# A change to a kernel

A Trainium2 kernel in raw Bass. Each change is traced through the code before it is run; then its result is given, and at the end why.

## The inputs

From the reference program:

~~~python
D_MODEL = 1024
BATCH = 1
SEQ = 256
DEPTH = 1
MEM_TOKENS = 256
EPS = 1e-6
MLA_HEADS = 8
MLA_NOPE = 64
MLA_ROPE = 32
MLA_V = 64
MLA_Q_RANK = 256
MLA_KV_RANK = 128
ROPE_BASE = 10000.0
Q_BLOCK = 128
HY_WIDTH = D_MODEL - MLA_HEADS * MLA_V
HY_ORDER = 2
HY_DIRS = 2
HY_BANDS = 16
HY_EMB = 1 + 2 * HY_BANDS
HY_FFN = 64
HY_TARGET = 1e-2
HY_FAST_PCT = 0.3
HY_SLOW_PCT = 1.5
OFF_Q = 0
OFF_KV = OFF_Q + MLA_Q_RANK
OFF_KR = OFF_KV + MLA_KV_RANK
OFF_HY = OFF_KR + MLA_ROPE
IN_COLS = OFF_HY + 3 * HY_WIDTH
MEM_HEADS = 4
MEM_HEAD_DIM = D_MODEL // MEM_HEADS
N_GROUPS = 4
EXPERTS_PER_GROUP = 8
TOP_K_IN_GROUP = 2
D_EXPERT = 256
D_MIX = D_MODEL
D_LRU = D_MIX // 2
D_ATTN = D_MIX - D_LRU
N_LRU_BLOCKS = 8
LRU_BLOCK = D_LRU // N_LRU_BLOCKS
CONV_WIDTH = 4
LRU_C = 8.0
N_HEADS = 8
HEAD_DIM = D_ATTN // N_HEADS
MOBA_BLOCK = 256
MOBA_TOPK = 3
Q_CHUNK = 32
REL_BUCKETS = 32
REL_MAX_DIST = 128
N_EXPERTS = N_GROUPS * EXPERTS_PER_GROUP
EXPERT_TOPK = 2
MOE_ROWS = 128
N_MOD = 6
def setup_inputs(seed=0):
    out = dict(first_inputs(seed))
    for name, value in second_inputs(seed + 1).items():
        if name != "x":
            out[name + "_2"] = value
    return out
def setup_inputs(seed=0):
    import zlib
    import numpy as np
    out = dict(_drawn_inputs(seed))
    spreads = {}
    factors = {'q_norm_g': 2.975,
     'hy_freq': 5.737,
     'attn_out_g': 3.166,
     'hy_out_g': 2.954,
     'cross_norm_g': 8.0,
     'mem_norm_g': 5.685,
     'ffn_norm_g': 3.702,
     'b_route_group': 7.656,
     'b_route_expert': 4.25,
     'final_norm_g': 20.798,
     'b_ada_2': 3.617,
     'conv_b_2': 8.0,
     'w_gate_a_2': 3.259,
     'b_gate_a_2': 64.0,
     'b_gate_x_2': 23.312,
     'rel_bias_2': 2.814,
     'norm_lru_g_2': 94.589,
     'norm_attn_g_2': 79.118,
     'ln1_b_2': 2.69,
     'b_router_group_2': 38.42,
     'b_router_expert_2': 60.756,
     'ln2_b_2': 2.76}
    for name, (base, spread) in spreads.items():
        noise = np.random.default_rng([zlib.crc32(name.encode()), seed]).standard_normal(out[name].shape)
        drawn = base * np.exp(spread * noise) if base else spread * noise
        out[name] = __import__('jax').numpy.asarray(drawn.astype(out[name].dtype))
    for name, factor in factors.items():
        out[name] = (out[name] * factor).astype(out[name].dtype)
    return out
~~~

## The kernel

This version passes the check below. Parts that the changes do not touch are left out, as marked.

~~~python
import itertools
from contextlib import ExitStack
import concourse.bass as bass
import numpy as np
from concourse import mybir
F32 = mybir.dt.float32
F32R = mybir.dt.float32r
I32 = mybir.dt.int32
ALU = mybir.AluOpType
ACT = mybir.ActivationFunctionType
AXX = mybir.AxisListType.X
P = 128
S = 256
D = 1024
KD = D // P
TT = S // P
H1, NOPE, ROPE, VD = 8, 64, 32, 64
# ... lines 18 to 29 left out
SORTED = NPAIR + PAD
NX = {b: NPAIR // w for b, w in WIN.items()}
XSTART, XEXPERT, XCOUNT, XRANK = NE, NE + 16, NE + 32, NE + 40
RING = 4
SLOT = 3 * KD * FE
# ... lines 35 to 50 left out
COL_AT, _n = {}, 0
for _name, _w in COLS:
    COL_AT[_name] = _n
    _n += _w
NCOL = _n
TABS = [("ident", P), ("stack", PAD), ("ones", P), ("tri", P), ("iota", NPAIR), ("g99", G), ("e99", EPG),
        ("negt", TT), ("ffold", 4), ("kcos", TT * ROPE), ("ksin", TT * ROPE), ("qtab", S)]
TAB_AT, _n = {}, 0
for _name, _w in TABS:
    TAB_AT[_name] = _n
    _n += _w
NTAB = _n
def _tables():
# ... lines 64 to 114 left out
    z = np.concatenate([(pos / S)[:, None], np.cos(za), -np.sin(za)], 1).T
    feat = np.zeros((P, S), f)
    feat[:EMB] = z[:, np.concatenate([p, [P], np.arange(S - 1, P, -1)])]
    n = np.arange(2 * S) - (S - 1)
    exact = BUCKETS // 2
    large = exact + (np.log(np.maximum(n, 1).astype(f) / f(exact)) / f(np.log(MAX_DIST / exact))
                     * f(BUCKETS - exact)).astype(np.int32)
    bucket = np.where(n < 0, BUCKETS, np.where(n < exact, n, np.minimum(large, BUCKETS - 1)))
    onehot = np.zeros((P, 2 * S), f)
    onehot[bucket, np.arange(2 * S)] = 1
# ... lines 125 to 133 stand in the diff
RUNG = [NE - 2, NE - 1]
MOE_AT = [UNITS1, UNITS1 + RUNG[0] + len(UNITS2)]
PLACE.update({n: UNITS1 + RUNG[0] + i for i, (n, _) in enumerate(UNITS2)})
GU = 2 * KD * FE
FEAT = S + 2 * FFN
STAGES = [("f1", 1, (1,)), ("hT", 4, (6, 7, 2, 4)), ("lat", 2, (3, 0)), ("f2", 1, (5,)), ("f3_0", 4, (1, 6, 7, 2)),
          ("f3_1", 4, (4, 3, 0, 5)), ("hy0", 2, (1, 6)), ("sp0", 5, (7, 2, 4, 3, 0)), ("sp1", 5, (2, 5, 3, 0, 7)),
          ("hy1", 2, (4, 5)), ("hyT0", 2, (1, 6)), ("latT", 2, (7, 0)), ("ada0", 1, (1,)), ("hy2", 2), ("hyT1", 2),
# ... lines 142 to 161 stand in the diff
STAGES += _moe_stages(1)
STAGES += [("ada10", 1, (1,))]
STAGES += [("uT", 4, (3, 4, 5, 6)), ("xl", 2, (7, 0)), ("adac11", 1, (2,)), ("aq", 2, (3, 4)),
           ("ga", 2, (5, 6)), ("gx", 2, (7, 0)), ("ak", 2, (1, 2)), ("g1r", 2, (3, 4))]
STAGES += [("yl", 2, (6, 7)), ("av", 2, (4, 5)), ("as0", 1, (0,)), ("as1", 1, (1,))]
for _h in range(H1):
    STAGES += [(f"aT{_h}", 1, (2,))] + ([(f"as{_h + 2}", 1, (_h % 2,))] if _h + 2 < H1 else [])
    STAGES += {0: [("lss", 1, (5,))], 1: [("wpa0", 2, (6, 7))], 4: [("wpa1", 2, (6, 7))],
               6: [("wpb0", 1, (1,)), ("wpb1", 2, (4, 5))], 7: [("asa", 1, (0,))]}.get(_h, [])
    STAGES += [(f"ap{_h // 2}", 1, ((3, 4, 5, 3)[_h // 2],))] if _h % 2 == 0 else []
STAGES += [("wpc0", 1, (2,)), ("ass", 1, (0,)), ("g2r", 2, (7, 3))]
STAGES += _moe_stages(2)
PLACE_AT, _n, _used = {}, 0, [0] * 8
BESIDE_ADA = (2, 3, 4, 5, 6, 7, 0)
_cycle = BESIDE_ADA
for _name, _w, *_at in STAGES:
    if _name == "zs1":
        _cycle, _n = tuple(range(8)), _b + 1
    for _j in range(_w):
        _b = _at[0][_j] if _at else _cycle[(_n + _j) % len(_cycle)]
        PLACE_AT[_name, _j] = (_b, _used[_b])
        _used[_b] += 1
    _n += 0 if _at else _w
# ... lines 185 to 194 stand in the diff
SPLIT = ["lat", "hy0", "hy1", "hy2", "mk0", "mk1", "mv0", "mv1", "wo0", "wo1", "mq0", "mq1", "mo0", "mo1",
         "win0", "win2", "win3", "win1", "win4", "wp0", "wp1"]
CHUNKS = KD // 2
PARTS = [(_s, _c) for _s in SPLIT[:-3] for _c in range(CHUNKS)] \
    + [(_s, _c) for _s, _c0 in (("win4", 0), ("wp0", 0), ("win4", 2), ("wp1", 0), ("wp0", 2), ("wp1", 2)) for _c in (_c0, _c0 + 1)]
SQUARES = [("x", 2), ("l", 4), ("m", 2), ("ao", 2), ("z", 2), ("c", 4), ("r", 4), ("f", 4)]
ROOTS = [(_t, 1) for _t in ("x", "lq", "lkv", "m", "ao", "z", "lru")]
MOMENTS = [(0, 1), (3, 0)]
DEVS = [("c", 0), ("c", 1), ("r", 0), ("r", 1), (0, 0), (0, 1), "f", "a", (1, 0), (1, 1), (2, 0), (2, 1), (3, 0), (3, 1)]
# ... lines 204 to 212 left out
def two_blocks(nc, A, out):
    ctx = ExitStack()
    with ctx:
# ... lines 216 to 234 left out
        with ExitStack() as again:
            def twice(name, shape):
                return again.enter_context(nc.sbuf_tensor(name, shape, F32))
            ring = twice("ring", [P, RING, SLOT])
# ... lines 239 to 241 left out
        rounded = {t.name: sb(t.name + "_r", shape, F32R)
                   for t, shape in ((ring, [P, RING, SLOT]), (HTf, [P, KD * S]), (XNf, [P, TT * D]), (arena, [P, AR]))}
        bank = [ctx.enter_context(nc.psum_tensor(f"bank{i}", [P, 512], F32)) for i in range(8)]
        bias_rows = nc.dram_tensor("bias_rows", (H1, 2 * S), F32, kind="Internal").ap()
# ... lines 246 to 259 left out
        def area(at, n):
            assert at + n <= AR
            return arena[:, at:at + n]
# ... lines 263 to 290 left out
        QT, KT = three(HTf[:, :], H1), three(XNf[:, :], H1)
# ... lines 292 to 296 left out
        at = 2 * KD * SORTED
        gu_sb = area(at, 512)
        expert_at = at
# ... lines 300 to 307 left out
        sel = three(area(at + 3584, 1024), TT)
        y_high, y_low, y_gated = area(at + 1024, 512), area(at + 1536, 512), area(KD * SORTED + NPAIR, 512)
        onto = {1: three(area(at + 2560, 512), 2), 2: three(area(KD * SORTED, 512), 2)}
        listed, listed_x = [area(at + 3072 + 64 * q, 64).rearrange("p (e c) -> p e c", c=2) for q in range(2)]
        hb_x = {b: three(area(at + 3456, 2 * w), 2) for b, w in WIN.items()}
        y_last, y_last_low = area(at + 5632, 512), area(at + 6144, 512)
        turn_x, cur = area(at + 3200, 64), three(area(at + 3296, 4), 2)
        ranked = {b: area(at + 4608, 512).rearrange("p (q g s) -> p q g s", q=4, s=w) for b, w in WIN.items()}
        pairs = area(at + 5120, 256).rearrange("p (q e c) -> p q e c", q=4, c=2)
        alpha = area(at + 5376, P)
# ... lines 318 to 320 left out
        oneh, relb, brow = area(at + 5632, 512), area(at + 5504, H1), area(at + 6144, 512)
        turned = area(0, S)
        route_at = at + 6656
# ... lines 324 to 327 left out
        BT = three(area(0, 3072), H1)
# ... lines 329 to 354 left out
        def ready(eng, stage, j=0):
            b, use = place(stage, j)
            eng.wait_ge(sem(f"bank_free{b}"), use + 1)
        def expert_banks(b):
            return [bank[i] for i in EXPERT[b]]
        def slot(i):
            return i % RING
        def arrived(eng, name):
            i = PLACE[name]
            eng.wait_ge(sem(f"slot_full{slot(i)}"), 16 * (i // RING + 1))
            return ring[:, slot(i), :]
        def vacated(sp, i):
# ... lines 367 to 369 left out
            for b, m in enumerate(MOE_AT):
# ... lines 371 to 373 left out
            name = next(n for n, q in PLACE.items() if q == prev)
            if name in ADA_DONE:
                sp.wait_ge(sem("ada_done"), ADA_DONE[name])
                return
            stage, j = LAST[name]
# ... lines 379 to 385 left out
        def part_at(name, c):
            cols = (dict(UNITS + UNITS2)[name]) // KD
            u = ring[:, slot(PLACE[name]), :]
# ... lines 389 to 397 left out
                        got(act, f"wpa{name[2]}", 1)
                    else:
                        act.wait_ge(sem("w_used"), 2 * SPLIT.index(name) + c - 1 - (name == "wp1"))
                if name in ("wp0", "wp1") and c >= 2:
                    act.wait_ge(sem("wp_gated"), 2 * int(name[2]) + c - 1)
                w, h = part_at(name, c)
                nc.scalar.activation(R(h), w, ACT.Copy).then_inc(sem("w_high"), 1)
        def low(dve, name, chunks):
            for c in chunks:
                dve.wait_ge(sem("w_high"), chunks_to(name, c))
# ... lines 408 to 414 stand in the diff
        ssq_o, rstd_o = stat(4), stat(4)
        ssq_c, rstd_c = stat(4), stat(2)
        ssq_r, rstd_r = stat(4), stat(2)
        ssq_f, sum_f, eps_f, dev_f, dev_u, scale_f = [stat(n) for n in (4, 2, 2, 2, 2, 2)]
        nmax, rsum, rinv = three(stat(16), H1), three(stat(16), H1), three(stat(16), H1)
        xmax, xsum, xinv = three(stat(8), XH), three(stat(8), XH), three(stat(8), XH)
        amax, asum, ainv = three(stat(16), H1), three(stat(16), H1), three(stat(16), H1)
        bn_ = [[stat(12) for _ in range(TT)] for _ in range(4)]
        mv_ = [three(stat(4), TT) for _ in range(4)]
# ... lines 424 to 427 left out
        sum_z, half_z, mean_z, ssq_z = [{at: bn_[at[0]][at[1]][:, q:q + 1] for at in MEANS} for q in (9, 8, 10, 11)]
# ... lines 429 to 449 left out
        mk8, tm8, mk8b = [{1: three(x1, NX[1]), 2: three(XNf[:, 512 * q:512 * q + NX[2] * NE], NX[2])}
                          for q, x1 in enumerate((area(KD * SORTED, 512), area(at + 3584, 512), area(at + 4096, 512)))]
        xst, xid, xrk = [{1: area(at + 5632 + q, 16), 2: XNf[:, 1536 + q:1552 + q]} for q in (0, 16, 32)]
# ... lines 453 to 461 left out
        def _(sp):
            def load(i, src, width):
                vacated(sp, i)
                sp.dma_start(ring[:, slot(i), 0:width], src).then_inc(sem(f"slot_full{slot(i)}"), 16)
            def experts(b):
                base = MOE_AT[b]
                w = W_MOE[b]
                if b == 0:
                    sp.wait_ge(sem("skip_z"), TT * ORDER)
                    for j in range(2):
# ... lines 472 to 478 stand in the diff
                first = 3 * RING
                ways = 2 - b
                def beside_ring(n, q):
                    e = RING + n % 2
                    sp.dma_start(outside[n][0][q], three(w[e, :, q * GU // 2:(q + 1) * GU // 2], 4)
                                 ).then_inc(sem(f"outside{n % 2}"), 16)
                def filled(stage, j=0):
                    k, use = place(stage, j)
                    sp.wait_ge(sem(f"bank_full{k}"), use + 1)
# ... lines 488 to 504 left out
                for e in range(RING + ways, first):
# ... lines 506 to 508 left out
                    sp.dma_start(ring[:, slot(base + q), 0:GU], w[e, :, 0:GU]).then_inc(sem(f"slot_full{slot(base + q)}"), 16)
                    sp.wait_ge(sem(f"down_done{b + 1}"), last_user + 1)
                    sp.dma_start(ring[:, slot(base + q), GU:SLOT], w[e, :, GU:SLOT]).then_inc(sem(f"slot_down{q}"), 16)
                with sp.Fori(first, NE - RING + 1, RING) as e0:
                    for r in range(RING):
                        q = (r - ways) % RING
                        s = slot(base + q)
                        src = w[bass.ds(e0 + r, 1)].rearrange("a p f -> p (a f)")
                        sp.wait_ge(sem(f"gu_done{b + 1}"), e0 + (r - RING + 1))
                        sp.dma_start(ring[:, s, 0:GU], src[:, 0:GU]).then_inc(sem(f"slot_full{s}"), 16)
                        sp.wait_ge(sem(f"down_done{b + 1}"), e0 + (r - RING + 1))
                        sp.dma_start(ring[:, s, GU:SLOT], src[:, GU:SLOT]).then_inc(sem(f"slot_down{q}"), 16)
                s = slot(base + 2 - 2 * b)
                sp.wait_ge(sem("routed"), b + 1)
                if b == 1:
# ... lines 524 to 526 left out
                    sp.dma_start(ring[:, slot(base + 3), 0:GU], src[:, 0:GU]).then_inc(sem(f"slot_full{slot(base + 3)}"), 16)
                    sp.wait_ge(sem("down_done2"), NE - RING + 1)
                    sp.dma_start(ring[:, slot(base + 3), GU:SLOT], src[:, GU:SLOT]).then_inc(sem("slot_down3"), 16)
                n = sp.value_load(tabi[0:1, XCOUNT:XCOUNT + 1], min_val=0, max_val=NX[b + 1] - 1)
                sp.wait_ge(sem(f"down_done{b + 1}"), NE - RING + 1 + b)
                with sp.If(n > 0):
                    with sp.Fori(0, n) as j:
                        e = sp.value_load(tabi[0:1, bass.ds(XEXPERT + b + j, 1)], min_val=0, max_val=NE - 1)
                        sp.wait_ge(sem(f"extra_down{b + 1}"), j + 1)
                        sp.dma_start(ring[:, s, :], w[bass.ds(e, 1)].rearrange("a p f -> p (a f)")
                                     ).then_inc(sem(f"extra_w{b + 1}"), 16)
                return n
            at = dict(UNITS)["filt"] - FEAT
# ... lines 540 to 543 left out
            sp.dma_start(ring[:, slot(0), at:at + FEAT], A["filt"][:, at:at + FEAT]).then_inc(sem("feat"), 16)
            load(PLACE["lat"], A["lat"], dict(UNITS)["lat"])
            sp.wait_ge(sem("tab"), 32)
            sp.dma_start(tab[:, P:NTAB], A["tab"][:, P:NTAB]).then_inc(sem("tab"), 16)
            sp.dma_start(ring[:, slot(0), 0:at], A["filt"][:, 0:at]).then_inc(sem(f"slot_full{slot(0)}"), 16)
            sp.dma_start(dft, A["dft"]).then_inc(sem("dft"), 16)
            early = ("hy0", "hy1", "ada0", "mla", "hy2")
            for name, width in [(n, dict(UNITS)[n]) for n in early] + UNITS[2 + len(early):]:
                load(PLACE[name], A[name], width)
# ... lines 553 to 556 left out
            for i, (name, width) in enumerate(UNITS2):
                if slot(MOE_AT[0] + RUNG[0] + i) == slot(MOE_AT[0] + 2) and i < RING:
# ... lines 559 to 568 left out
        def _(pe):
            mm, tr = nc.tensor.matmul, nc.tensor.transpose
            def occupy(stage, j, n, w=ident, x=T("iota")[:, 0:256]):
                b, use = place(stage, j)
                if use:
                    pe.wait_ge(sem(f"bank_free{b}"), use)
                for _ in range(n):
                    mm(bank[b][:, 0:256], w, x, start=True, stop=True)
# ... lines 577 to 615 left out
            def channel_out(stage, units, x, x_low, src):
                for u, name in enumerate(units):
# ... lines 618 to 635 left out
            fw = ring[:, slot(PLACE["filt"]), :]
# ... lines 637 to 639 left out
            occupy("hT", 0, 8, still[:, 0:P], still[:, P:P + 256])
# ... lines 641 to 678 left out
            def z_spectrum(n):
                for j, (m, src) in enumerate(zip(fwd, (zsum, zdiff, zdiff, zsum))):
# ... lines 681 to 683 left out
            def convolve(n):
                pe.wait_ge(sem("dft"), 16)
                pe.wait_ge(sem("product"), TT * (n + 1))
                for j, (m_r, f_r, m_i, f_i) in enumerate(((inv[0], 0, inv[1], 1), (inv[2], 1, inv[3], 0))):
# ... lines 688 to 691 left out
            def ada(i):
                first, end = ADA_SETS[i]
                w = three(arrived(pe, f"ada{i}")[:, 0:4096], KD)
                if i == first:
                    ada_bank[first] = take(pe, f"ada{first}")
                row = 6 - (i - first)
                for k in range(KD):
                    g = 32 * (k % 4)
                    last = mm(ada_bank[first][g:g + 32, :], cm[:, k, row:row + 32], w[:, k, :],
                              start=i == first and k < 4, stop=i == end - 1 and k >= 4)
                if i == end - 1:
                    full(last, f"ada{first}")
                else:
                    last.then_inc(sem("ada_done"), 1)
            def ada_col(i):
                first, end = ADA_SETS[i]
                n = end - first
                ready(pe, f"ada{first}")
                ps = take(pe, f"adac{i}")
                rows = stack.rearrange("p (h i) -> p h i", h=2)[:, :, 0:n] if n > 1 else ones[:, 0:1]
                w = 2 * n if n > 1 else 1
                for c in range(4):
                    last = mm(ps[:, w * c:w * c + w], ada_sum(i)[:, c * P:(c + 1) * P], rows, start=True, stop=True)
                full(last, f"adac{i}")
            pe.wait_ge(sem("tab"), 32)
            transposed("hT", XN, KD, "xn_x")
            occupy("lat", 0, 7, still[:, 0:P], still[:, P:P + 256])
# ... lines 719 to 729 left out
            for j, srcs in ((0, (lat[:, :, 0:P], lat[:, :, P:QR])), (1, (lat[:, :, QR:QR + KVR], krb))):
                ps = take(pe, "latT", j)
                for a, src in enumerate(srcs):
# ... lines 733 to 736 left out
            ada(0)
# ... lines 738 to 766 left out
            def mla_scores(h):
                ps = take(pe, f"sc{h}")
                for t in range(TT):
                    last = mm(ps[:, t * S:(t + 1) * S], QT[:, h, t * P:(t + 1) * P], KT[:, h, :], start=True, stop=True)
                full(last, f"sc{h}")
# ... lines 772 to 779 left out
            ada(1)
            z_spectrum(0)
            for t in range(TT):
                ready(pe, "uv", t)
            for h in range(H1):
                ready(pe, f"sc{h}")
                probs_T(f"pT{h}", prob[:, h % 2])
                if h + 2 < H1:
                    mla_scores(h + 2)
                if h < 5:
                    ada(h + 2)
# ... lines 791 to 797 stand in the diff
                    for kt in range(TT):
                        last = mm(ps[:, t * VD:(t + 1) * VD], probT[:, h % 2, kt, t * P:(t + 1) * P],
                                  V1[:, kt, h * VD:(h + 1) * VD], start=kt == 0, stop=kt == TT - 1)
                full(last, f"pv{h}")
                if h == 2:
                    convolve(0)
                if h == 5:
                    z_spectrum(1)
            transposed("memT", mem, KD, "xn_m")
            convolve(1)
            channel_out("mk", ["mk0", "mk1"], HT, low_x, banks_of("memT"))
            token_out("mv", ["mv0", "mv1"], HT, low_x, banks_of("memT"))
            for j in range(4):
                ps = take(pe, "mixT", j)
                src, c = (AO, 2 * j) if j < 2 else (Z, 2 * j - 4)
                for a in range(2):
                    for t in range(TT):
                        pe.wait_ge(sem("normed"), upto(NORMS, "ao_n" if j < 2 else "z_n", t))
                        to, part = ps[:, a * S + t * P:a * S + (t + 1) * P], src[:, t, (c + a) * P:(c + a + 1) * P]
# ... lines 817 to 826 stand in the diff
                ready(pe, "mk", h)
                ps = take(pe, f"xs{h}")
                for t in range(TT):
                    for k in range(2):
                        last = mm(ps[:, t * S:(t + 1) * S], QX[:, 2 * h + k, t * P:(t + 1) * P], KM[:, 2 * h + k, :],
                                  start=k == 0, stop=k == 1)
                full(last, f"xs{h}")
            x_scores(0)
            x_scores(1)
            occupy("xT0", 0, 3)
# ... lines 837 to 839 left out
            for h in range(XH):
                if h + 1 < XH:
                    x_turned(h)
                if h + 2 < XH:
                    x_scores(h + 2)
                ready(pe, f"xT{h}")
                ps = take(pe, f"xv{h}")
                for d in range(2):
                    if (h, d) == (XH - 2, 1):
                        x_turned(XH - 1)
                    for m in range(TT):
# ... lines 851 to 859 stand in the diff
                    full(mm(ps[:, :], ones, dg[:, 4 * j:4 * j + 4, :].rearrange("p a b -> p (a b)"),
                            start=True, stop=True), stage, j)
            def slot_lists(b, ps):
                for q in range(4):
                    last = mm(ps[:, 0:2 * NE], ranked[b][:, q].rearrange("p g s -> p (g s)"),
                              pairs[:, q].rearrange("p e c -> p (e c)"), start=q == 0, stop=q == 3)
                return last
            def moe(b):
                if b == 2:
                    pe.wait_ge(sem("diag2"), 1)
                    gate_row("g2r", diag2)
                    occupy("rT2", 0, 10)
                transposed(f"rT{b}", XN, KD, f"xn_r{b}")
                pe.wait_ge(sem("wr"), 16 * b)
                ps = take(pe, f"rt{b}")
                for k in range(KD):
                    ready(pe, f"rT{b}", k // 2)
                    g = 64 * (k % 2)
                    n = min(64, KD * (G + NE) - k * (G + NE))
                    last = mm(ps[g:g + n, 0:S], wr[:, b - 1, k * (G + NE):k * (G + NE) + n], HT[:, k, :],
                              start=k < 2, stop=k >= KD - 2)
                full(last, f"rt{b}")
                ps = take(pe, f"rl{b}")
                ready(pe, f"rt{b}")
                for t in range(TT):
# ... lines 885 to 892 stand in the diff
                def start_sum(js):
                    for j in js:
                        acc[j] = take(pe, f"sct{b}", j)
                        mm(acc[j][:, :], ident if b == 1 else alpha, X[:, j // 2, (j % 2) * 512:(j % 2 + 1) * 512],
                           start=True, stop=False)
                start_sum(range(3 if b == 1 else 4))
                occupy(f"cnt{b}", 0, 2)
                pe.wait_ge(sem("hot"), 2 * b - 1)
                ps = take(pe, f"cnt{b}")
                def token_places(out, more):
# ... lines 903 to 917 left out
                occupy(f"gx{b}", 0, 1 if b == 1 else 2)
                def gather(k, t):
                    for i, x in enumerate((xn_high, xn_low)):
# ... lines 921 to 937 left out
                def beside_first():
# ... lines 939 to 941 left out
                    if b == 1:
# ... lines 943 to 945 left out
                        full(mm(ps[0:H1, :], relb[0:BUCKETS + 1, :], oneh[0:BUCKETS + 1, :], start=True, stop=True), "bias")
# ... lines 947 to 1007 left out
                def gate_arrived(e, r):
# ... lines 1009 to 1014 left out
                    pe.wait_ge(sem(f"slot_full{slot(base + q)}"), (e - r) * (16 // RING) + 16 * (i // RING + 1))
                    return halves(ring[:, slot(base + q), :])
                def down_arrived(e, r):
# ... lines 1018 to 1024 left out
                    return ring[:, slot(base + q), GU:SLOT]
# ... lines 1026 to 1058 left out
                for e in range(unrolled):
                    step(e, e % RING, ({0: (0, 1), 1: (0,)}).get(e, ()))
# ... lines 1061 to 1071 left out
                with pe.If(n > 0):
                    with pe.Fori(0, n) as j:
                        w = ring[:, slot(base + 4 - 2 * b), :]
# ... lines 1075 to 1090 left out
            occupy("xl", 0, 4)
            ada(10)
            transposed("uT", XN, KD, "xn_u")
            ada(11)
            channel_out("xl", ["win0"], HT, low_x, banks_of("uT"))
            ada_col(11)
# ... lines 1097 to 1116 left out
            def first_scores(c):
                if c == 1:
# ... lines 1119 to 1122 left out
                    occupy("aT0", 0, 4)
# ... lines 1124 to 1159 left out
            def beside(h):
                if h == 0:
                    occupy("ap0", 0, 2)
# ... lines 1163 to 1169 left out
                elif h in (4, 5):
                    if h == 4:
                        occupy("ap2", 0, 2)
# ... lines 1173 to 1181 left out
            for h in range(H1):
# ... lines 1183 to 1187 left out
                if h + 2 < H1:
# ... lines 1189 to 1211 left out
        def _(act):
# ... lines 1213 to 1243 left out
            dec = ring[:, slot(PLACE["filt"]), 2048:4096]
# ... lines 1245 to 1281 left out
            def copies(stage, dsts):
                for j, dst in enumerate(dsts):
# ... lines 1284 to 1289 left out
            def ada_evac(i):
                stage = f"ada{ADA_SETS[i][0]}"
                ps = got(act, stage)
                free(A_(ada_sum(i), ps[:, :], ACT.Copy), stage)
# ... lines 1294 to 1346 left out
            def mla_exp(h):
                ps = got(act, f"sc{h}")
# ... lines 1349 to 1352 left out
                free(last, f"sc{h}")
            mla_exp(0)
            mla_exp(1)
            for h in range(H1):
                if h == 5:
                    ada_evac(6)
                ps = got(act, f"pT{h}")
                if h >= 2:
                    got(act, f"pv{h - 2}")
                free(A_(probT[:, h % 2, :, :], three(ps[:, :], TT), ACT.Copy), f"pT{h}")
                if h + 2 < H1:
                    mla_exp(h + 2)
                if h == 0:
                    act.wait_ge(sem("product"), TT)
                    act.dma_start(mem, A["mem"].rearrange("(t p) d -> p t d", p=P)).then_inc(sem("mem_in"), 16)
                if h == 4:
                    act.wait_ge(sem("mem_in"), 16)
                    act.wait_ge(sem("zed"), TT)
# ... lines 1371 to 1376 stand in the diff
            high(act, "mk0", (2, 3))
            act.wait_ge(sem("zed"), 2 * TT)
            squares("z", lambda t: Z[:, t, :], lambda t: junk[:, 0:HW], ssq_o[:, 2:4], lambda t: None)
            high(act, "mk1", (0, 1))
            channel_evac("mk", KM, 2, None)
            high(act, "mk1", (2, 3))
            high(act, "mv0", (0, 1))
            ps = got(act, "mk", 2)
            A_(KM[:, 4, :], ps[:, 0:S], ACT.Copy)
            free(A_(KM[:, 5, :], ps[:, S:2 * S], ACT.Copy), "mk", 2)
            for u in range(2):
                high(act, f"mv{u}", (2, 3))
                high(act, ("mv1", "wo0")[u], (0, 1))
                ps = got(act, "mv", 2 * u)
                free(A_(VM[:, 0, u * 512:(u + 1) * 512], ps[:, :], ACT.Copy), "mv", 2 * u)
            high_evac("mixT", HT, 4, lambda k: C("attn_out_g", k))
# ... lines 1393 to 1399 left out
                    act.wait_ge(sem("eps"), n)
                    act.wait_ge(sem("squares"), squared[0])
                    A_(dev[:, t:t + 1], sums[:, 2 + t:3 + t], ACT.Sqrt, scale=1.0 / D, bias=eps[:, t:t + 1]
                       ).then_inc(sem("dev"), 1)
            high(act, "wo0", (2, 3))
            high(act, "wo1", (0, 1, 2))
            for t in range(TT):
                half_squares("wo", 0, t, ssq_c)
            high(act, "wo1", (3,))
            act.wait_ge(sem("zeros"), 1)
# ... lines 1410 to 1416 stand in the diff
            channel_evac("mq", QX, 2, None)
            high(act, "mq1", (2, 3))
            ps = got(act, "mq", 2)
            A_(QX[:, 4, :], ps[:, 0:S], ACT.Copy)
            free(A_(QX[:, 5, :], ps[:, S:2 * S], ACT.Copy), "mq", 2)
            link(A_(idle, eps_2, ACT.Exp))
            def x_out(h):
                ps = got(act, f"xv{h}")
                A_(R(oT[:, 2 * h:2 * h + 2, :]), three(ps[:, :], 2), ACT.Copy).then_inc(sem("x_high"), 1)
            for h in range(XH):
# ... lines 1427 to 1441 left out
            high(act, "mo0", (0,))
# ... lines 1443 to 1445 left out
            high(act, "mo0", (1,))
            x_out(XH - 2)
            x_out(XH - 1)
            high(act, "mo0", (2, 3))
            high(act, "mo1", (0, 1, 2))
            for t in range(TT):
                half_squares("mo", 0, t, ssq_r)
            high(act, "mo1", (3,))
            link(A_(idle, eps_2, ACT.Sqrt))
            deviations("mo", ssq_r, eps_r, dev_r, 2)
            def moe(b):
                if b == 1:
                    gain, shift = (lambda k: C("ffn_norm_g", k)), None
                else:
                    gain, shift = (lambda k: mod[:, 32 + k:33 + k]), (lambda k: mod[:, 24 + k:25 + k])
                act.wait_ge(sem("normed"), upto(NORMS, f"xn_r{b}", 0))
                A_(R(xn_high[:, 0, :]), XN[:, 0, :], ACT.Copy).then_inc(sem("xn_high"), 1)
                if b == 2:
# ... lines 1464 to 1471 stand in the diff
                act.wait_ge(sem("logits"), 2 * b - 1)
                A_(ex2, m2, ACT.Exp).then_inc(sem("logit_exp"), 1)
                act.wait_ge(sem("logits"), 2 * b)
                A_(gex, cand4, ACT.Exp).then_inc(sem("logit_exp"), 1)
                for k in (0, 1, 2, 3, 4, 6) if b == 1 else range(0, KD, 2):
                    ps = got(act, f"gx{b}", k)
                    if shift is None:
                        last = A_(xsT[:, k, 0:NPAIR], ps[:, :], ACT.Copy, scale=gain(k))
                    else:
# ... lines 1481 to 1508 left out
                for e in range(RING):
# ... lines 1510 to 1514 left out
                    elif b == 1:
                        ps = got(act, "bias")
                        free(A_(brow[0:H1, :], ps[0:H1, :], ACT.Copy), "bias")
                        ready(act, "bias")
                        act.dma_start(bias_rows, brow[0:H1, :]).then_inc(sem("bias_out"), 16)
# ... lines 1520 to 1574 left out
            for o, nk in ((0, S), (S, P)):
                act.dma_start(BT[:, :, o:o + nk], bass.AP(bias_rows.tensor, P, [[1, P], [2 * S, H1], [1, nk]])
# ... lines 1577 to 1585 left out
            ada_evac(11)
# ... lines 1587 to 1645 left out
            for h in range(H1):
# ... lines 1647 to 1650 left out
                if h + 2 < H1:
# ... lines 1652 to 1705 left out
        def _(dve):
# ... lines 1707 to 1801 left out
            def modulation(i):
                ps = got(dve, f"adac{i}")
                first, end = ADA_SETS[i]
                n = end - first
                to, bias = [v.rearrange("p (i c) -> p c i", c=4) for v in (mod[:, 4 * first:4 * end], C("b_ada_2", 4 * first, 4 * n))]
                if n == 1:
                    free(V.tensor_tensor(to, three(ps[:, 0:4], 4), bias, ALU.add), f"adac{i}")
                    return
                parts = ps[:, 0:8 * n].rearrange("p (c h i) -> p c h i", c=4, h=2)
                link(V.tensor_tensor(to, parts[:, :, 0, :], bias, ALU.add))
                free(V.tensor_tensor(to, to, parts[:, :, 1, :], ALU.add), f"adac{i}")
# ... lines 1813 to 1907 left out
            V.tensor_copy(KT[64:128, :, :], latTb[64:128, 3:4, :].broadcast_to([64, H1, S])).then_inc(sem("k_rope"), 1)
# ... lines 1909 to 1938 left out
            def mla_max(h):
                ps = got(dve, f"sc{h}")
# ... lines 1941 to 1948 left out
            for h in range(H1):
                if h + 2 < H1:
                    mla_max(h + 2)
                ready(dve, f"sc{h}")
                link(V.reciprocal(rinv[:, h, :], rsum[:, h, :]))
                if h == 5:
                    modulation(6)
                ps = got(dve, f"pv{h}")
                free(V.tensor_tensor(AO[:, :, h * VD:(h + 1) * VD], three(ps[:, 0:TT * VD], TT),
                                     rinv[:, h, :].unsqueeze(2).broadcast_to([P, TT, VD]), ALU.mult), f"pv{h}")
# ... lines 1959 to 1965 left out
            low(dve, "mk0", (0, 1))
            low_evac("memT", HT, low_x, 4, lambda k: C("mem_norm_g", k))
            gated(1, lambda: low(dve, "mk0", (2,)))
            low(dve, "mk0", (3,))
            dve.wait_ge(sem("zed"), 2 * TT)
            normalised("ao", lambda t: AO[:, t, :], lambda t: AO[:, t, :], rstd_o, "ao_n")
            low(dve, "mk1", (0, 1))
            normalised("z", lambda t: Z[:, t, :], lambda t: Z[:, t, :], rstd_o[:, 2:4], "z_n")
            channel_evac("mk", KM, 2, None)
            low(dve, "mk1", (2, 3))
            low(dve, "mv0", (0, 1))
            channel_evac("mk", KM, 4, None, even=3)
            for u in range(2):
                low(dve, f"mv{u}", (2, 3))
                low(dve, ("mv1", "wo0")[u], (0, 1))
                ps = got(dve, "mv", 2 * u + 1)
                free(V.tensor_copy(VM[:, 1, u * 512:(u + 1) * 512], ps[:, :]), "mv", 2 * u + 1)
            low_evac("mixT", HT, low_m, 4, lambda k: C("attn_out_g", k))
# ... lines 1984 to 1993 left out
                    ps = got(dve, stage, j)
                    x = X[:, t, u * 512:(u + 1) * 512]
                    free(V.tensor_tensor(x, x, ps[:, :], ALU.add), stage, j)
            def scaled(tag, dev, rstd, done):
                for t in range(TT):
                    dve.wait_ge(sem("dev"), DEVS.index((tag, t)) + 1)
                    link(V.reciprocal(rstd[:, t:t + 1], dev[:, t:t + 1]))
                    V.tensor_scalar(XN[:, t, :], X[:, t, :], rstd[:, t:t + 1], None, ALU.mult).then_inc(sem("normed"), 1)
                norm_done(done)
# ... lines 2003 to 2009 stand in the diff
            low(dve, "mq1", (2, 3))
            channel_evac("mq", QX, 4, None, even=3)
            def x_max(h):
                ps = got(dve, f"xs{h}")
                link(V.reduce_max(xmax[:, h, :], three(ps[:, :], TT), AXX))
                V.tensor_scalar(xmax[:, h, :], xmax[:, h, :], -float(XHD ** -0.5), None, ALU.mult
                                ).then_inc(sem("x_max"), 1)
            def x_out(h):
                ps = got(dve, f"xv{h}")
# ... lines 2019 to 2033 left out
            low(dve, "mo0", (0, 1))
            x_out(XH - 2)
            x_out(XH - 1)
            residual("mo", ("mo0", "mo1"), "r", ssq_r, eps_r)
# ... lines 2038 to 2056 left out
            def moe(b):
# ... lines 2058 to 2063 left out
                channel_evac(f"rT{b}", HT, 4, gain, shift)
# ... lines 2065 to 2070 left out
                ps = got(dve, f"rl{b}")
# ... lines 2072 to 2074 left out
                free(V.tensor_tensor(L, lg, biasr[b - 1].unsqueeze(1).broadcast_to([P, TT, G + NE]), ALU.add), f"rl{b}")
                ready(dve, f"rl{b}")
# ... lines 2077 to 2089 left out
                                           ohg.unsqueeze(3).broadcast_to([P, TT, G, EPG]),
                                           oh.unsqueeze(2).broadcast_to([P, TT, G, EPG]), ALU.mult)
                link(V.tensor_tensor(cand8, oh1, oh2, ALU.add))
                outer(M12, cand8).then_inc(sem("hot"), 1)
                dve.wait_ge(sem("hot"), 2 * b - 1)
                for t in range(TT):
                    last = V.tensor_tensor_scan(ahead_of[:, t, 1:NE + 1], M12[:, t, :], zero32, 0.0, ALU.add, ALU.add)
                last.then_inc(sem("hot"), 1)
                V.tensor_tensor(m2, i2, m1, ALU.subtract).then_inc(sem("logits"), 1)
                V.tensor_tensor(cand4, lgg, gmx.unsqueeze(2).broadcast_to([P, TT, G]), ALU.subtract
# ... lines 2100 to 2107 stand in the diff
                free(of_tokens(got(dve, f"cnt{b}")), f"cnt{b}")
                ready(dve, f"cnt{b}")
                link(V.reduce_sum(pos_both, prod4.rearrange("p k t e -> p (k t) e"), AXX))
                iota = T("iota")
                for t in range(TT):
                    link(V.tensor_scalar(R(sel[:, t, :]), iota, pos1[:, t:t + 1], None, ALU.is_equal))
                    V.scalar_tensor_tensor(out=R(sel[:, t, :]), in0=iota, scalar=pos2[:, t:t + 1], in1=R(sel[:, t, :]),
                                           op0=ALU.is_equal, op1=ALU.add).then_inc(sem(f"sel{b}"), 1)
                dve.wait_ge(sem("logit_exp"), 2 * b - 1)
                dve.wait_ge(sem("logit_exp"), 2 * b)
# ... lines 2118 to 2134 left out
                def sorted_part(k, ps, cols):
                    if shift is None:
                        return V.tensor_scalar(xsT[:, k, cols], ps[:, cols], gain(k), None, ALU.mult)
                    return V.tensor_scalar(xsT[:, k, cols], ps[:, cols], gain(k), shift(k), ALU.mult, ALU.add)
                def sorted_out(k):
                    ps = got(dve, f"gx{b}", k)
                    if k == KD - 1:
                        sorted_part(k, ps, slice(0, WIN[b])).then_inc(sem("pad"), 1)
                    free(sorted_part(k, ps, slice(WIN[b] if k == KD - 1 else 0, NPAIR)), f"gx{b}", k)
                if b == 2:
# ... lines 2145 to 2150 stand in the diff
                wide, gu_sum, sg, hb, xwin = expert_tiles(b)
                V.memset(xsT[:, :, NPAIR:SORTED], 0.0).then_inc(sem("pad"), 1)
                dve.wait_ge(sem("pad"), 3 * b - 2)
                second = window(1, 1)
                for k in range(5 if b == 1 else 3, KD, 2):
                    sorted_out(k)
                dve.wait_ge(sem("pad"), 3 * b)
                for k in range(0, KD):
                    ready(dve, f"gx{b}", k)
                V.tensor_copy(xwin[:, 1], xsT[:, :, bass.ds(second, wide)]).then_inc(sem(f"xwin{b}"), 1)
# ... lines 2161 to 2208 left out
                mk, tm, mb = mk8[b][r], tm8[b][r], mk8b[b][r]
# ... lines 2210 to 2219 left out
                def extra_slots():
                    link(V.tensor_tensor(mk, slots, each(xe1), ALU.is_ge))
                    link(V.tensor_tensor(mb, slots, each(xi1), ALU.is_lt))
                    link(V.tensor_tensor(mk, mk, mb, ALU.mult))
                    link(V.tensor_tensor(tm, slots, each(xe1), ALU.subtract))
                    link(V.tensor_scalar(tm, tm, 1.0, float(wide), ALU.add, ALU.mult))
                def extra_starts():
                    link(V.tensor_tensor(mb, tm, mk, ALU.mult))
# ... lines 2228 to 2233 left out
                    link(V.tensor_tensor(tm, tm, mk, ALU.mult))
                    link(V.reduce_sum(xst[b][r, 0:n], tm, AXX))
                def extra_experts():
                    link(V.tensor_tensor(mk, mk, each(T("iota")[r, 0:NE]), ALU.mult))
                    link(V.reduce_sum(xid[b][r, 0:n], mk, AXX))
# ... lines 2239 to 2405 left out
            modulation(11)
# ... lines 2407 to 2443 left out
            def a_norm(h):
                dve.wait_ge(sem("a_prob"), TT * (h + 1))
                link(V.reciprocal(ainv[:, h, :], asum[:, h, :]))
                for t, cols in enumerate((slice(0, P), slice(P, P + S))):
# ... lines 2448 to 2489 left out
            for h in range(H1):
# ... lines 2491 to 2498 left out
                if h + 1 < H1:
# ... lines 2500 to 2504 left out
                if h + 2 < H1:
# ... lines 2506 to 2587 left out
        def _(pool):
# ... lines 2589 to 2612 left out
            for n, m in enumerate((krb[:, :, :], cm[:, :, :], zero32)):
# ... lines 2614 to 2616 left out
            for b, name in enumerate(("rbias", "rbias_2")):
# ... lines 2618 to 2665 left out
def _arrays(i):
# ... lines 2667 to 2686 left out
    uq = g["w_uq"][0].reshape(QR, H1, NOPE + ROPE)
    half = ROPE // 2
    uq = np.concatenate([uq, uq[:, :, NOPE + half:], uq[:, :, NOPE:NOPE + half]], 2).reshape(QR, H1 * P)
    ukv = g["w_ukv"][0].reshape(KVR, H1, NOPE + VD)
    a["mla"] = np.concatenate([_ktiles(uq), ukv[:, :, :NOPE].reshape(KVR, -1), ukv[:, :, NOPE:].reshape(KVR, -1)], 1)
    for name, key in (("mk", None), ("mv", None), ("wo", "w_out"), ("mq", "w_mq"), ("mo", "w_mo"), ("wp", "w_out_2")):
        w = g["w_mkv"][0][:, :D] if name == "mk" else g["w_mkv"][0][:, D:] if name == "mv" else g[key][0]
        for u in range(2):
            a[f"{name}{u}"] = _ktiles(w[:, u * 512:(u + 1) * 512])
    for u in range(12):
        a[f"ada{u}"] = _ktiles(g["w_ada_2"][0][:, u * 512:(u + 1) * 512])
# ... lines 2698 to 2704 left out
    for q, name in enumerate(("w_gate_a_2", "w_gate_x_2")):
# ... lines 2706 to 2724 left out
~~~

## The check

Each version is built for the chip and then run in the instruction-level simulator with its race detector on. The run must end, and the outputs must be finite and agree with the reference within bounds. A version can fail by a data race, a semaphore race, a deadlock, NaN or inf, wrong values, a read of memory that it has not written, or a refusal by the build. The simulator fills memory that was never written with NaN and refuses most reads of bytes that still belong to an earlier tile.

## Change 1, to the kernel above

~~~diff
--- before.py
+++ after.py
@@ -125,9 +125,8 @@
     return t, dft, filt, feat, onehot
 UNITS = [("filt", 2048 + 2048 + 512 + 64 + 256 + 64 + 64), ("lat", KD * LAT), ("hy0", KD * HW), ("hy1", KD * HW), ("hy2", KD * HW),
          ("ada0", 4096), ("mla", 2 * H1 * P + H1 * NOPE + H1 * VD)] \
-    + [(f"ada{i}", 4096) for i in range(1, 7)] \
-    + [(n, 4096) for n in ("mk0", "mk1", "mv0", "mv1", "wo0", "wo1", "ada7", "mq0", "mq1", "mo0", "mo1", "ada8",
-                           "ada9")]
+    + [(f"ada{i}", 4096) for i in range(1, 9)] \
+    + [(n, 4096) for n in ("mk0", "mk1", "mv0", "mv1", "wo0", "wo1", "ada9", "mq0", "mq1", "mo0", "mo1")]
 UNITS1 = len(UNITS)
 UNITS2 = [(n, 4096) for n in ("ada10", "win0", "ada11", "win2", "win3", "win1", "win4", "wp0", "wp1")]
 PLACE = {n: i for i, (n, _) in enumerate(UNITS)}
@@ -142,20 +141,20 @@
           ("uq", 4), ("uk", 4), ("uv", 2), ("hyT2", 2)]
 STAGES += [("sc0", 1), ("sc1", 1), ("zs0", 4)]
 for _h in range(H1):
-    STAGES += [(f"pT{_h}", 1)] + ([(f"sc{_h + 2}", 1)] if _h + 2 < H1 else []) + ([("adac6", 1)] if _h == 5 else []) + [(f"pv{_h}", 1)]
+    STAGES += [(f"pT{_h}", 1)] + ([(f"sc{_h + 2}", 1)] if _h + 2 < H1 else []) + ({5: [("adac6", 1)], 6: [("ada7", 1)]}.get(_h, [])) + [(f"pv{_h}", 1)]
     if _h == 2:
         STAGES += [("cv0", 2)]
     if _h == 5:
         STAGES += [("zs1", 4)]
-STAGES += [("memT", 4), ("cv1", 2), ("mk", 4), ("mv", 4), ("mixT", 4), ("wo", 4), ("ada7", 1), ("cT", 4), ("adac7", 1), ("mq", 4),
+STAGES += [("memT", 4), ("cv1", 2), ("mk", 4), ("mv", 4), ("mixT", 4), ("wo", 4), ("ada9", 1), ("adac8", 1), ("cT", 4), ("adac9", 1), ("mq", 4),
            ("xs0", 1), ("xs1", 1)]
 for _h in range(XH):
     STAGES += [(f"xT{_h}", 1)] + ([(f"xs{_h + 2}", 1)] if _h + 2 < XH else []) + [(f"xv{_h}", 1)]
-STAGES += [("ada8", 1), ("mo", 4)]
+STAGES += [("mo", 4)]
 EXPERT = {1: (6, 7, 5, 0), 2: (4, 5, 6, 7)}
 def _moe_stages(b):
     one = b == 1
-    return [(f"rT{b}", 4, ((5, 6, 1, 0), (7, 4, 5, 6))[b - 1])] + [(f"rt{b}", 1, ((2,), (4,))[b - 1]), (f"rl{b}", 1, ((3,), (5,))[b - 1])] + [("adac9", 1, (4,))] * one \
+    return [(f"rT{b}", 4, ((5, 6, 1, 0), (7, 4, 5, 6))[b - 1])] + [(f"rt{b}", 1, ((2,), (4,))[b - 1]), (f"rl{b}", 1, ((3,), (5,))[b - 1])] \
         + ([("cnt1", 1, (7,)), ("cns1", 1, (0,)), ("sct1", 4, (1, 2, 3, 4))] if one else [("sct2", 4, (0, 1, 2, 3)), ("cnt2", 1, (6,)), ("cns2", 1, (7,))]) \
         + [(f"gx{b}", 8, ((5, 6, 7, 0, 5, 6, 7, 0), (4, 5, 6, 7, 4, 5, 6, 7))[b - 1])] \
         + ([("slots1", 1, (0,)), ("bias", 1, (5,))] if one else [("slots2", 1, (5,))])
@@ -185,10 +184,10 @@
 LAST = {"filt": ("sp1", 2), "lat": ("lat", 1), "hy0": ("hy0", 1), "hy1": ("hy1", 1), "hy2": ("hy2", 1), "mla": ("uv", 1)}
 for _s, _st in (("mk", "mk"), ("mv", "mv"), ("wo", "wo"), ("mq", "mq"), ("mo", "mo")):
     LAST.update({f"{_s}0": (_st, 1), f"{_s}1": (_st, 3)})
-LAST.update({f"ada{_i}": (f"adac{_i}", 0) for _i in (6, 7, 11)})
-LAST["ada9"] = ("ada8", 0)
-ADA_SETS = {_i: _s for _s in ((0, 7), (7, 8), (8, 10), (10, 12)) for _i in range(*_s)}
-ADA_DONE = {f"ada{_i}": _n + 1 for _n, _i in enumerate((0, 1, 2, 3, 4, 5, 8, 10))}
+LAST.update({f"ada{_i}": (f"adac{_i}", 0) for _i in (6, 9, 11)})
+LAST["ada8"] = ("ada7", 0)
+ADA_SETS = {_i: _s for _s in ((0, 7), (7, 9), (9, 10), (10, 12)) for _i in range(*_s)}
+ADA_DONE = {f"ada{_i}": _n + 1 for _n, _i in enumerate((0, 1, 2, 3, 4, 5, 7, 10))}
 LAST.update({f"win{_i}": (_st, 1) for _i, _st in enumerate(("xl", "yl", "aq", "ak", "av"))})
 LAST.update({"wp0": ("wpb1", 0), "wp1": ("wpb1", 1)})
 MIX = {(0, 0): ("wpb0", 0), (0, 1): ("wpc0", 0), (1, 0): ("wpb1", 0), (1, 1): ("wpb1", 1)}
@@ -408,7 +407,7 @@
                 w, h = part_at(name, c)
                 nc.vector.tensor_tensor(R(w), w, R(h), ALU.subtract).then_inc(sem("w_low"), 1)
         def ada_sum(i):
-            return area(at + 3584, 512) if i == 9 else ring[:, slot(PLACE[f"ada{i}"]), 4096:4608]
+            return ring[:, slot(PLACE[f"ada{i}"]), 4096:4608]
         ssq_x, rstd_x = stat(2), stat(2)
         ssq_l, rstd_l = stat(4), stat(4)
         ssq_m, rstd_m = stat(2), stat(2)
@@ -472,7 +471,7 @@
                         k, use = place("mixT", j)
                         sp.wait_ge(sem(f"bank_full{k}"), use + 1)
                     sp.dma_start(outside[0][1], w[RING, :, GU:SLOT]).then_inc(sem("outside0"), 16)
-                for e in ((2, 0, 1, 3), range(RING))[b]:
+                for e in range(RING):
                     load(base + e, w[e, :, 0:GU], GU)
                     sp.dma_start(ring[:, slot(base + e), GU:SLOT], w[e, :, GU:SLOT]
                                  ).then_inc(sem(f"slot_down{e}"), 16)
@@ -791,7 +790,7 @@
                 elif h == 5:
                     ada_col(6)
                 else:
-                    occupy(f"pv{h}", 0, 1)
+                    ada(h + 1)
                 ready(pe, f"pT{h}")
                 ps = take(pe, f"pv{h}")
                 for t in range(TT):
@@ -817,10 +816,11 @@
                         last = mm(to, part, turned_back(ident), start=True, stop=True) if j >= 2 and t else tr(to, part, ident)
                 full(last, "mixT", j)
             token_out("wo", ["wo0", "wo1"], HT, low_m, banks_of("mixT"))
-            ada(7)
-            occupy("cT", 0, 3)
+            ada(9)
+            ada_col(8)
+            occupy("cT", 0, 2)
             transposed("cT", XN, KD, "xn_c")
-            ada_col(7)
+            ada_col(9)
             channel_out("mq", ["mq0", "mq1"], HT, low_m, banks_of("cT"))
             def x_scores(h):
                 ready(pe, "mq", h)
@@ -851,9 +851,8 @@
                         last = mm(ps[:, d * S:(d + 1) * S], VM[:, m, h * XHD + d * P:h * XHD + (d + 1) * P],
                                   probT[:, h % 2, m, :], start=m == 0, stop=m == TT - 1)
                 full(last, f"xv{h}")
-            ada(8)
             token_out("mo", ["mo0", "mo1"], oT, low_m, [(f"xv{h}", 0) for h in range(XH)])
-            ada(9)
+            occupy("rT1", 0, 3)
             def gate_row(stage, dg):
                 for j in range(2):
                     ps = take(pe, stage, j)
@@ -885,8 +884,6 @@
                     last = mm(ps[:, t * 64:t * 64 + G + NE], turned[:, t * P:(t + 1) * P], stack[:, 0:G + NE],
                               start=True, stop=True)
                 full(last, f"rl{b}")
-                if b == 1:
-                    ada_col(9)
                 acc = {}
                 if b == 2:
                     pe.wait_ge(sem("diag2"), 2)
@@ -1371,6 +1368,7 @@
                     for t in range(TT):
                         square(junk_m, three(mem[:, t, :], 2), ssq_m[:, t:t + 1])
             high(act, "mk0", (0, 1))
+            ada_evac(8)
             ready(act, "pv7")
             squares("ao", lambda t: AO[:, t, :], lambda t: junk[:, 0:HW], ssq_o, lambda t: None)
             high_evac("memT", HT, 4, lambda k: C("mem_norm_g", k))
@@ -1410,7 +1408,7 @@
             link(A_(idle, eps_2, ACT.Sqrt))
             high(act, "mq0", (0, 1))
             deviations("wo", ssq_c, eps_c, dev_c, 1)
-            ada_evac(7)
+            ada_evac(9)
             high_evac("cT", HT, 4, lambda k: C("cross_norm_g", k))
             high(act, "mq0", (2, 3))
             high(act, "mq1", (0, 1))
@@ -1464,8 +1462,6 @@
                     A_(alpha, ident, ACT.Copy, scale=ALPHA).then_inc(sem("diag2"), 1)
                 channel_evac(f"rT{b}", HT, 4, gain, shift)
                 A_(R(xn_high[:, 1, :]), XN[:, 1, :], ACT.Copy).then_inc(sem("xn_high"), 1)
-                if b == 1:
-                    ada_evac(9)
                 ps = got(act, f"rt{b}")
                 free(A_(turned, ps[:, 0:S], ACT.Copy), f"rt{b}")
                 link(A_(idle, eps_2, ACT.Exp))
@@ -2003,7 +1999,8 @@
             residual("wo", ("wo0", "wo1"), "c", ssq_c, eps_c, lambda: low(dve, "mq0", (0, 1)))
             scaled("c", dev_c, rstd_c, "xn_c")
             low_evac("cT", HT, low_m, 4, lambda k: C("cross_norm_g", k))
-            modulation(7)
+            modulation(8)
+            modulation(9)
             low(dve, "mq0", (2, 3))
             low(dve, "mq1", (0, 1))
             channel_evac("mq", QX, 2, None)
@@ -2100,8 +2097,6 @@
                                 ).then_inc(sem("logits"), 1)
                 outer(M1, oh1)
                 link(outer(M2, oh2))
-                if b == 1:
-                    modulation(9)
                 def of_tokens(ps):
                     return V.tensor_tensor(prod4, M_both, three(ps[:, 0:2 * NE], TT).unsqueeze(1).broadcast_to([P, 2, TT, NE]),
                                            ALU.mult)
@@ -2145,6 +2140,7 @@
                     sorted_out(1)
                 rank_of_slot(b, iota[:, 0:WIN[b]]).then_inc(sem("lists"), 1)
                 if b == 1:
+                    ready(dve, "adac8")
                     ready(dve, "adac9")
                     link(V.tensor_scalar(mod[:, 8:16], mod[:, 8:16], 1.0, None, ALU.add))
                     V.tensor_scalar(mod[:, 32:40], mod[:, 32:40], 1.0, None, ALU.add).then_inc(sem("mod"), 1)
~~~

### Trace

1. Hunks, in order.
- UNITS: ada7 and ada8 move in front of mk0, and ada9 takes the place after wo1. The ring order changes.
- STAGES: an `ada7` stage at h=6; `ada9`, `adac8` and `adac9` around cT; the old `ada8` and MoE `adac9` stages go. Bank assignment changes.
- LAST, ADA_SETS, ADA_DONE: the sets become (7,9) and (9,10); ada8 is released at ("ada7", 0).
- `ada_sum`: always in the ring slot, columns 4096:4608.
- Expert loads: order 0,1,2,3.
- PE: `ada(h + 1)` at h=6,7; `ada(9)`, `ada_col(8)`, `ada_col(9)`; ada(8) and ada(9) around mo go, and so does the MoE `ada_col(9)`.
- ACT: `ada_evac(8)` after the first mk0 highs, `ada_evac(9)` before cT, and the MoE evacuation goes.
- DVE: `modulation(8)` and `modulation(9)` after cT, and an extra `ready(dve, "adac8")`.

2. Ring placement. filt..hy2 are units 0..4, ada0 5, mla 6, ada1..ada8 7..14, mk0 15, mk1 16, mv0 17, mv1 18, wo0 19, wo1 20, ada9 21, mq0 22, mq1 23, mo0 24, mo1 25. UNITS1 is 26 before and after, so MOE_AT does not move. With `i % RING`: ada7 is in slot 1, ada8 in 2, mk0 in 3, mk1 in 0, mv0 in 1, mv1 in 2, ada9 in 1, mo1 in 1.

3. Do the loads wait on something that can come? mk0 (15) follows ada5 and mk1 (16) follows ada6, which is released at adac6 at h=5. mv0 (17) follows ada7. ADA_DONE gives ada7 the value 7: ada(0)..ada(5) increment six times, ada(6) ends its set, ada(7) is the seventh. ada(8) and ada(9) end sets, and ada(10) is the eighth, matching the enumeration. mv1 (18) follows ada8, released when `ada(8)` has filled the ada7 bank. ada9 (21) follows mv0, and mo1 (25) follows ada9, released at adac9. The expert loads follow units 22, 23, 24, 25, now in order of use. No circular wait appears.

4. Banks. From h=6 the cycle gives pT6 n, ada7 n+1, pv6 n+2, pT7 n+3, pv7 n+4, memT n+5..n+8, cv1 n+9 and n+10. So the first cv1 bank is that of ada7. `ada_evac(8)` frees it and needs only `high(act, "mk0", (0, 1))` and ada(8) to have run; mk0 needs ada5, long done. PE reaches ada(8) at h=7, before memT. This closes without deadlock. For adac8 at k: cT is k+1..k+4, adac9 k+5, mq k+6..k+9, so mq bank 2 waits for `modulation(8)`, which stands on DVE before the mq evacuations. That closes too.

5. Arithmetic of the new sets. `ada(7)` has row 6 and `ada(8)` row 5. `start=i == first and k < 4` and `stop=i == end - 1 and k >= 4` keep one group per 32-row strip over both calls. `ada_col(8)` has n=2, writes w=4 columns per c, and `modulation(8)` reads 8*n=16 columns into mod[:, 28:36]. `ada_col(9)` has n=1 and fills 36:40 through the ones column. Together these cover 28..39, as the old sets did.

6. Who owns the sums between evacuation and `ada_col`? `ada_sum(6)` is in slot 0 (unit 12), and LAST["ada6"] is adac6, so the slot is held until the sum is consumed. `ada_sum(9)` is in slot 1 (unit 21), held until adac9; `ada_sum(11)` is held until adac11. `ada_sum(8)` is in slot 2 (unit 14), columns 4096:4608, but `LAST["ada8"] = ("ada7", 0)` releases the slot once `ada(8)` has filled the bank, before `ada_col(8)`. The old code released its ada9 slot the same early way, but kept that sum in `area(at + 3584, 512)`.

7. Does something write slot 2, columns 4096:4608, before `ada_col(8)`? The DMA of mv1 has width 4096 and fills only 0:4096, so the load itself leaves the sum alone. The next writer of the slot is `high`: `w, h = part_at(name, c)` and then `R(h)` is written. `part_at` begins with `u = ring[:, slot(PLACE[name]), :]`, the whole 6144-wide slot; its return is left out.

8. Where can h be? A unit of 4096 gives cols=512 and CHUNKS=4, so a chunk is 1024 wide. GU is 4096 and SLOT 6144, leaving 2048 columns, exactly two chunk copies. The wait before a high copy is `w_used >= 2 * SPLIT.index(name) + c - 1`: for c=2 this is one count past the preceding names' two each, for c=3 two counts past. So chunks 2 and 3 reuse the places of chunks 0 and 1 of the same name. A buffer shared between names would need counts for chunks 2 and 3 of the previous name too, which a stride of 2 per name does not supply. The printed lines therefore point to h at 4096:5120 and 5120:6144 of the unit's own slot, though the exact return line is not shown.

9. Order on ACT: `ada_evac(8)` after `high(act, "mk0", (0, 1))`; then mk0, mk1 and mv0; then in the u=0 trip `high(act, "mv1", (0, 1))`, and `high(act, "mv1", (2, 3))` at u=1. All stand before mixT and wo. PE runs `channel_out("mk")`, `token_out("mv")`, mixT, `token_out("wo")`, `ada(9)` and only then `ada_col(8)`. So mv1's high copies land in slot 2 well before the sum is read.

10. Is it a race or a fixed result? The mv1 high copies stand after `ada_evac(8)` on ACT, with waits between, so they follow the evacuation. PE needs the split mv1 weights for `token_out("mv")`, which precedes `ada_col(8)`. The overwrite is ordered before the read. On a chip PE reads initialised, finite bytes that belong to the value weights, on every schedule.

11. Effect. `ada_col(8)` sums groups of mv1 high parts instead of the ada7 and ada8 products, so mod[:, 28:36] holds the bias plus an unrelated number. The second MoE reads `mod[:, 32 + k]` as gain and `mod[:, 24 + k]` as shift, so k=4..7 of the shift and k=0..3 of the gain are off. Nothing recomputes them.

12. Remaining places. `occupy("rT1", 0, 3)` writes a bank only after its last free. The added `ready(dve, "adac8")` waits on a bank that DVE itself freed earlier, so it passes. The slot 1 sum of ada9 is protected through LAST, and mo1 is loaded after adac9.

13. Weighing: waits, banks and set arithmetic close. The one fault is the lifetime of `ada_sum(8)`, whose slot passes to mv1 while the sum is still needed. It rests on the inferred place of h, which the w_used stride and the 2048 spare columns support. The forecast is finite wrong modulation values, without a race or hang.

Verdict before the run: it gives wrong values (chance of passing: 13 in 100).

### Result

The version failed with a data race.

~~~text
RaceCondition: Single-core race (core 0)
READ(ring) without proper synchronization with prior op WRITE(ring_r) which is Activation instruction #178, but this READ is only synchronized with Activation instructions through #176.
Prior Instruction I-4883 : ACT Activation wait:S[slot_full2]>=96 out=[dt.float32r@ring_r_set+16384:[[24576, 128], [1, 1024]]] in=[dt.float32@ring_set+12288:[[24576, 128], [1, 1024]], 0, 1, 0] func=ActivationFunctionType.Copy  update:S[w_high]++1
Current Instruction I-1812 :  PE Matmult wait:S[bank_free3]>=14 out=[dt.float32@bank3_set:[[512, 128], [1, 4]]] in=[dt.float32@tab_set+128:[[1362, 128], [32, 2], [1, 2]], dt.float32@ring_set+16384:[[24576, 128], [1, 128]]] start_tensor_calc=True stop_tensor_calc=True tile_size=(128, 128) tile_position=(0, 0) 
  F
~~~

## Trying a fix

Step 6 named it: `ada_sum(8)` outlives its slot. The message's reader is `ada_col(8)`, `ring_set+16384`, slot 2. Its writer waits `slot_full2>=96`, unit 22: step 9's mv1 overwrite is followed by the first high copy of mq0, which nothing orders with `ada_col(8)`. The message is cut after it.

~~~diff
--- before.py
+++ after.py
@@ -147,5 +147,5 @@
     if _h == 5:
         STAGES += [("zs1", 4)]
-STAGES += [("memT", 4), ("cv1", 2), ("mk", 4), ("mv", 4), ("mixT", 4), ("wo", 4), ("ada9", 1), ("adac8", 1), ("cT", 4), ("adac9", 1), ("mq", 4),
+STAGES += [("memT", 4), ("cv1", 2), ("adac8", 1), ("mk", 4), ("mv", 4), ("mixT", 4), ("wo", 4), ("ada9", 1), ("cT", 4), ("adac9", 1), ("mq", 4),
            ("xs0", 1), ("xs1", 1)]
 for _h in range(XH):
@@ -185,6 +185,5 @@
 for _s, _st in (("mk", "mk"), ("mv", "mv"), ("wo", "wo"), ("mq", "mq"), ("mo", "mo")):
     LAST.update({f"{_s}0": (_st, 1), f"{_s}1": (_st, 3)})
-LAST.update({f"ada{_i}": (f"adac{_i}", 0) for _i in (6, 9, 11)})
-LAST["ada8"] = ("ada7", 0)
+LAST.update({f"ada{_i}": (f"adac{_i}", 0) for _i in (6, 8, 9, 11)})
 ADA_SETS = {_i: _s for _s in ((0, 7), (7, 9), (9, 10), (10, 12)) for _i in range(*_s)}
 ADA_DONE = {f"ada{_i}": _n + 1 for _n, _i in enumerate((0, 1, 2, 3, 4, 5, 7, 10))}
@@ -805,4 +804,5 @@
             transposed("memT", mem, KD, "xn_m")
             convolve(1)
+            ada_col(8)
             channel_out("mk", ["mk0", "mk1"], HT, low_x, banks_of("memT"))
             token_out("mv", ["mv0", "mv1"], HT, low_x, banks_of("memT"))
@@ -818,5 +818,4 @@
             token_out("wo", ["wo0", "wo1"], HT, low_m, banks_of("mixT"))
             ada(9)
-            ada_col(8)
             occupy("cT", 0, 2)
             transposed("cT", XN, KD, "xn_c")
@@ -1964,4 +1963,5 @@
             gated(1, lambda: low(dve, "mk0", (2,)))
             low(dve, "mk0", (3,))
+            modulation(8)
             dve.wait_ge(sem("zed"), 2 * TT)
             normalised("ao", lambda t: AO[:, t, :], lambda t: AO[:, t, :], rstd_o, "ao_n")
@@ -2000,5 +2000,4 @@
             scaled("c", dev_c, rstd_c, "xn_c")
             low_evac("cT", HT, low_m, 4, lambda k: C("cross_norm_g", k))
-            modulation(8)
             modulation(9)
             low(dve, "mq0", (2, 3))
~~~

`LAST["ada8"]` now holds mv1 until `adac8`, so every later writer of slot 2 follows the read. `ada_col(8)` runs before mk and needs no mv1. The fourth mv bank is that of `adac8`, freed by `modulation(8)` before the mk evacuations; from mixT to mq the eight-bank distances match the passing version. The risk lies in left-out lines of `vacated` and in a hidden second fault of the changed MoE entry. Chance of passing: 80 in 100.

The patched version passed the check.

The run confirms the pairing of `LAST` with an earlier `ada_col(8)`; no hunk was tested alone, and the patched version was not run on a chip. It cures the fault. It gives up the late place of `adac8` and the early load of mv1, behind which SP's later loads queue. "before the mk evacuations" holds on DVE; nothing printed orders ACT's after `modulation(8)`. Sums 6, 9 and 11 were already held.

## Why change 1 failed

The deciding rule is the message's own: a read must be ordered with another engine's write to the same bytes. The Trainium skill's overview likewise calls unsynced concurrent access to one memory a real hazard. Before the change, the sum whose slot was released early, `ada_sum(9)`, lay in `area(at + 3584, 512)`, outside the ring. A chip would be harmed too: the `mv1` overwrite is fixed by order.

The trace in hindsight. Steps 6 to 8 found the right buffer, the early release and the place of `h`. Step 9 went wrong by stopping at the first later tenant: "All stand before mixT and wo" is true of the copies it lists, the last of them `mv1`'s, but `mq0`'s copy into the same slot is not among them. Step 10's "The overwrite is ordered before the read" is likewise true of `mv1`, but its "on every schedule" is false, since `mq0`'s copy may replace those bytes before or during the read. Step 13's "The one fault" holds for the lifetime of the sum, but its "without a race" is false for the same reason.

Step 2 had already put `mq0` at unit 22, and 22 % 4 is 2, the same slot. `high(act, "mq0", (0, 1))` is printed before `deviations("wo")` and `ada_evac(9)`, while `ada_col(8)` is printed after `ada(9)`; nothing printed makes ACT wait for adac8 before that high copy.

The wrong values of step 11 follow from the `mv1` overwrite, but the detector stopped the run first, so they were not seen. That the sums would be of `mv1` high parts is not certain either, since parts of `mq0` may stand there by the time of the read. In the patched version both writers come after the read.

To carry over. When a value outlives the release of its ring slot, list every later tenant of that slot until one whose load is ordered after the last read of the value, and compare each tenant's writes to those bytes with that read across engines. A first overwrite that is ordered does not rule out a later one that races.
